# A change to a kernel

A Trainium2 kernel in raw Bass. Each change is traced through the code before it is run; then its result is given, and at the end why.

## The inputs

From the reference program:

~~~python
D_MODEL = 1024
BATCH = 1
SEQ = 1024
DEPTH = 2
CTX_LEN = 256
GRID_W = 64
N_MIXERS = 2
EPS = 1e-6
N_MOD = 6
POOL_WINDOWS = (2, 4, 8, 16)
POOL_GROUPS = 4
POOL_GROUP_DIM = D_MODEL // POOL_GROUPS
MLSTM_HEADS = 8
MLSTM_V_DIM = D_MODEL // MLSTM_HEADS
MLSTM_QK_DIM = MLSTM_V_DIM // 2
MLSTM_QK_WIDTH = MLSTM_HEADS * MLSTM_QK_DIM
MLSTM_V_WIDTH = MLSTM_HEADS * MLSTM_V_DIM
MLSTM_IN_WIDTH = 2 * MLSTM_QK_WIDTH + 2 * MLSTM_V_WIDTH + 4 * MLSTM_HEADS
MLSTM_CHUNK = 64
D_FF = ((8 * D_MODEL // 3 + 255) // 256) * 256
CONV_K = 3
N_POOL_LAYERS = (DEPTH + 1) // 2
N_MLSTM_LAYERS = DEPTH // 2
kernel_name = 'hybrid_pool_mlstm_dit_block'
_drawn_inputs = setup_inputs
def setup_inputs(seed: int = 0) -> dict:
    key = jax.random.key(seed)
    ks = jax.random.split(key, 20)
    nrm = jax.random.normal
    f32 = jnp.float32
    b_gate = jnp.concatenate([0.1 * nrm(ks[10], (N_MLSTM_LAYERS, 2 * MLSTM_HEADS), f32),
                              3.0 + 0.5 * nrm(ks[11], (N_MLSTM_LAYERS, 2 * MLSTM_HEADS), f32)], axis=-1)
    return {
        'x': nrm(ks[0], (BATCH, SEQ, D_MODEL), f32),
        'c': nrm(ks[1], (BATCH, D_MODEL), f32),
        'ctx': nrm(ks[2], (BATCH, CTX_LEN, D_MODEL), f32),
        'c_ctx': nrm(ks[3], (D_MODEL,), f32),
        'mod_w': nrm(ks[4], (DEPTH, D_MODEL, N_MOD * D_MODEL), f32) * D_MODEL ** -0.5,
        'mod_b': 0.02 * nrm(ks[5], (DEPTH, N_MOD * D_MODEL), f32),
        'norm_g': 1.0 + 0.05 * nrm(ks[6], (DEPTH, 4, D_MODEL), f32),
        'pool_w': nrm(ks[7], (N_POOL_LAYERS, POOL_GROUPS, POOL_GROUP_DIM, POOL_GROUP_DIM), f32) * POOL_GROUP_DIM ** -0.5,
        'pool_scale': 1.0 + 0.05 * nrm(ks[8], (N_POOL_LAYERS, D_MODEL), f32),
        'mlstm_w_in': nrm(ks[9], (N_MLSTM_LAYERS, D_MODEL, MLSTM_IN_WIDTH), f32) * D_MODEL ** -0.5,
        'mlstm_b_gate': b_gate,
        'mlstm_conv_w': nrm(ks[12], (N_MLSTM_LAYERS, CONV_K, CONV_K, 1, 2 * MLSTM_QK_WIDTH), f32) / CONV_K,
        'mlstm_conv_b': 0.02 * nrm(ks[13], (N_MLSTM_LAYERS, 2 * MLSTM_QK_WIDTH), f32),
        'mlstm_w_out': nrm(ks[14], (N_MLSTM_LAYERS, MLSTM_V_WIDTH, D_MODEL), f32) * MLSTM_V_WIDTH ** -0.5,
        'ffn_w_in': nrm(ks[15], (DEPTH, D_MODEL, 2 * D_FF), f32) * D_MODEL ** -0.5,
        'ffn_conv_w': nrm(ks[16], (DEPTH, CONV_K, CONV_K, 1, D_FF), f32) / CONV_K,
        'ffn_conv_b': 0.02 * nrm(ks[17], (DEPTH, D_FF), f32),
        'ffn_w_out': nrm(ks[18], (DEPTH, D_FF, D_MODEL), f32) * D_FF ** -0.5,
    }
def setup_inputs(seed=0):
    import zlib
    import numpy as np
    out = dict(_drawn_inputs(seed))
    spreads = {}
    factors = {'ctx': 2.817, 'mlstm_conv_b': 5.006, 'ffn_conv_b': 5.22}
    for name, (base, spread) in spreads.items():
        noise = np.random.default_rng([zlib.crc32(name.encode()), seed]).standard_normal(out[name].shape)
        drawn = base * np.exp(spread * noise) if base else spread * noise
        out[name] = jnp.asarray(drawn.astype(out[name].dtype))
    for name, factor in factors.items():
        out[name] = (out[name] * factor).astype(out[name].dtype)
    return out
~~~

## The kernel

This version passes the check below. Parts that the changes do not touch are left out, as marked.

~~~python
from contextlib import ExitStack
import numpy as np
import concourse.bass as bass
from concourse import mybir
F32 = mybir.dt.float32
F32R = mybir.dt.float32r
ALU = mybir.AluOpType
ACT = mybir.ActivationFunctionType
P = 128
D = 1024
KT = D // P
TX = 1024
TC = 256
GRID = {"x": (16, 64), "c": (1, 256)}
TOK = {"x": TX, "c": TC}
# ... lines 16 to 18 left out
CH = 128
# ... lines 20 to 22 left out
PAD = 8
WT = 3072
CREDIT = 2
# ... lines 26 to 28 left out
PM_MODB, PM_G, PM_PS, PM_MCV, PM_GB, PM_EPS = 0, 96, 160, 168, 248, 249
# ... lines 30 to 32 left out
        self.index, self.stream, self.layer = index, stream, layer
        self.T = TOK[stream]
        self.R, self.W = GRID[stream]
        self.chunks = max(1, self.T // 512)
        self.cw = self.T // self.chunks
        self.j0 = index * FT
        self.k0 = k0
        self.y0 = y0
        self.tap0 = tap0
        self.taps = taps_of(stream)
# ... lines 43 to 54 left out
def build(nc, a):
    with ExitStack() as ctx:
        sems = {}
        def sem(name):
            if name not in sems:
                sems[name] = ctx.enter_context(nc.semaphore(name))
            return sems[name]
        base = (nc.sbuf_base + 63) // 64 * 64
        def at(name, offset, shape, dt=F32):
            return nc.alloc_sbuf_tensor_at(name, shape, dt, offset=base + offset)
        H_HI, H_LO, Y_AT, RAW, W_HI, W_LO, WORK = 0, 32768, 65536, 98304, 122880, 147456, 172032
        SMALL = WORK + 32768
        hx_hi = at("hx_hi", H_HI, [P, KT, TX], F32R)
        hx_lo = at("hx_lo", H_LO, [P, KT, TX], F32R)
        y_x = at("y_x", Y_AT, [P, KT, TX])
# ... lines 70 to 74 left out
        y_c = at("y_c", H_LO + 16384, [P, KT, TC])
        res_c = at("res_c", H_LO + 24576, [P, KT, TC])
        raw = at("raw", RAW, [P, 2, WT])
        w_hi = at("w_hi", W_HI, [P, 2, WT], F32R)
        w_lo = at("w_lo", W_LO, [P, 2, WT], F32R)
        modw = at("modw", RAW, [P, 4, 2048])
        in_c = at("in_c", W_HI + 8192, [P, KT, TC])
        mix_in_c = at("mix_in_c", W_HI + 16384, [P, KT, TC])
        mix_out_c = at("mix_out_c", W_LO, [P, KT, TC])
        pool_w = at("pool_w", W_LO + 8192, [P, 4, 2, 256])
        inv_x = at("inv_x", W_LO + 16384, [P, 4, 64])
        inv_c = at("inv_c", W_LO + 16384 + 1024, [P, 4, 256])
        modrow = at("modrow", W_LO + 21504, [P, 512])
        acc = at("acc", WORK, [P, TX])
        prod = at("prod", WORK + 4096, [P, TX])
        a_hi = at("a_hi", WORK + 8192, [P, 2, TX], F32R)
        a_lo = at("a_lo", WORK + 16384, [P, 2, TX], F32R)
        sq = at("sq", WORK, [P, 2, TX])
# ... lines 93 to 99 stand in the diff
        mc_hi = at("mc_hi", WORK + 8192, [P, KT, TC], F32R)
        mc_lo = at("mc_lo", WORK + 16384, [P, KT, TC], F32R)
        k_c = at("k_c", WORK + 24576, [P, 4, TC])
        stage = at("stage", WORK + 28672, [P, 2, 384])
        NT = NCH * CH
        gates = at("gates", WORK, [P, NT])
        gtmp = at("gtmp", WORK + 5120, [P, NT])
        logf = at("logf", WORK + 10240, [P, NT])
        gcum = at("gcum", WORK + 15360, [P, NT])
# ... lines 109 to 126 left out
        masks = at("masks", WORK + 12288, [P, 2, CH])
# ... lines 128 to 131 left out
        def little(name, shape, dt=F32):
            t = at(name, small[0], shape, dt)
            small[0] += (4 * int(np.prod(shape[1:])) + 31) // 32 * 32
            return t
        prm = little("prm", [P, N_PRM])
        fcv = little("fcv", [P, 2 * FT, 10])
        modt = little("modt", [P, 2, 96])
        der = little("der", [P, 2, 2, 4, KT])
        c_in = little("c_in", [P, KT, 2])
        c_pad = little("c_pad", [P, KT, 32])
        ident = little("ident", [P, P])
        ones = little("ones", [P, P])
        dens = little("dens", [P, 3, HEADS])
        assert base + small[0] <= nc.SBUF_PARTITION_SIZE_BYTES
        ps = ctx.enter_context(nc.psum_tensor("ps", [P, 8, 512], F32))
        def scratch(name, shape):
            return nc.dram_tensor(name, shape, F32, kind="Internal").ap()
        x_scr = scratch("x_scr", (2, P, KT, TX))
        xc_scr = scratch("xc_scr", (P, KT, TC))
        hc_scr = scratch("hc_scr", (P, KT, TC))
        v_scr = scratch("v_scr", (NCH, P, 1024))
        o_scr = scratch("o_scr", (8, P, 1024))
        row_scr = scratch("row_scr", (2, 64, NT))
        al_scr = scratch("al_scr", (64, NCH))
        def bank(b0, T):
# ... lines 157 to 165 stand in the diff
            c0 = layer * 48 + sec * 8
            return modt[:, 0 if s == "x" else 1, c0:c0 + 8]
        def derived(layer, which, s, d):
            return der[:, layer, 0 if s == "x" else 1, which, d:d + 1]
        def shift(layer, which, s, d):
            c0 = layer * 48 + 24 * which + d
            return modt[:, 0 if s == "x" else 1, c0:c0 + 1]
        def prmc(c):
            return prm[:, c:c + 1]
        norms = {}
        for n, key in enumerate(["c_in", "x_in", "c_mix", "c_pre2", "x_mix", "x_pre2", "x_ffn0",
                                 "c_ffn", "c_pre1", "x_pre1", "x_mlstm", "x_pre2b", "x_out"]):
            norms[key] = n
        posts = {k: n for n, k in enumerate(["c_mix", "x_mix", "x_ffn0", "c_ffn", "x_mlstm", "x_out"])}
        pres = {k: n for n, k in enumerate(["c_pre2", "x_pre2", "c_pre1", "x_pre1", "x_pre2b"])}
        splits = {k: n for n, k in enumerate(["x_pre2", "c_pre1", "x_pre1", "x_pre2b"])}
# ... lines 182 to 195 left out
        for t in range(8):
# ... lines 197 to 200 left out
            for n in range(NCH):
                cw = w if n >= 2 else max(0, min(16, 3 * t + 3) - m0) * P
# ... lines 203 to 223 left out
        def _(sp):
# ... lines 225 to 234 left out
                sp.wait_ge(sem("lo_in"), K + 1)
# ... lines 236 to 249 left out
            sp.wait_ge(sem("w_in_used"), FT + CREDIT)
            sp.wait_ge(sem("x_out"), 16 * KT)
# ... lines 252 to 256 left out
            sp.wait_ge(sem("xc_out"), 16 * KT)
            sp.dma_start(res_c[:], xc_scr).then_inc(sem("resc_in"), 16)
            for t in range(12):
                K = K_MIN + t
                tile(K, a["mlstm_w"][t], K % 2)
                if K == K_GATE:
                    sp.wait_ge(sem("rows_ready"), 3)
                    for n, src in enumerate((gr, ga)):
                        sp.dma_start(row_scr[n], src[0:64, :]).then_inc(sem("rows_out"), 16)
                    sp.dma_start(al_scr, gend[0:64, 3, :]).then_inc(sem("rows_out"), 16)
                    sp.wait_ge(sem("rows_out"), 48)
                    for dr in range(2):
                        for par in range(2):
                            src = al_scr[32 * dr + par:32 * dr + 8:2, :]
# ... lines 271 to 277 left out
                    for u, (dr, n) in enumerate(units):
# ... lines 279 to 282 left out
                        if n >= 2:
                            for par in range(2):
                                rows = slice(32 * dr + par, 32 * dr + 8, 2)
                                src = row_scr[0, rows, n * CH:n * CH + CH]
                                sp.dma_start(dmat[:, u % 2, 4 * par:4 * par + 4, :],
                                             src.unsqueeze(0).broadcast_to([P, 4, CH])).then_inc(sem(f"row_in{u % 2}"), 16)
                                src = row_scr[1, rows, n * CH:n * CH + CH]
                                sp.dma_start(qa[64 * par:64 * par + 64, u % 2],
                                             src.unsqueeze(0).broadcast_to([64, 4, CH])).then_inc(sem(f"row_in{u % 2}"), 16)
# ... lines 292 to 298 left out
            sp.wait_ge(sem("x_out"), 32 * KT)
            sp.dma_start(res_x[:], x_scr[1]).then_inc(sem("res_in"), 16)
            the_rest(p2)
            sp.wait_ge(sem("w_in_used"), 3 * FT + CREDIT)
            sp.wait_ge(sem("x_out"), 48 * KT)
            sp.dma_start(res_x[:], x_scr[0]).then_inc(sem("res_in"), 16)
            for d in range(KT):
                sp.wait_ge(sem("post_done"), 8 * posts["x_out"] + d + 1)
                sp.dma_start(a["out"][:, d, :], y_x[:, d, :]).then_inc(sem("out_done"), 16)
            sp.wait_ge(sem("out_done"), 16 * KT)
        @block.tensor
        def _(pe):
            def triple(out, whi, wlo, hhi, hlo, first, last):
                pe.matmul(out, whi, hhi, start=first, stop=False)
# ... lines 313 to 328 stand in the diff
                    pe.wait_ge(sem(f"modw_in{q % 4}"), 16 * (q // 4 + 1))
                    for g in range(4):
                        mm = pe.matmul(ps[32 * g:32 * g + 32, 0, :], c_pad[:, k, :], modw[:, q % 4, 512 * g:512 * g + 512],
                                       start=(k == 0), stop=(k == KT - 1), tile_position=(0, 32 * g))
                    mm.then_inc(sem("modw_used"), 1)
                pe.wait_ge(sem("modrow_ready"), r + 1)
                if r >= 1:
                    pe.wait_ge(sem("mod_done"), r)
                for b in range(4):
                    mm = pe.transpose(ps[:, 2, P * b:P * b + P], modrow[:, P * b:P * b + P], ident[:])
                mm.then_inc(sem("modcol_ready"), 1)
            def mixer(s, first):
# ... lines 341 to 346 stand in the diff
                        pe.wait_ge(sem("mix_in_ready"), first + 2 * g + 2)
                    if first + d >= 2:
# ... lines 349 to 371 stand in the diff
                                            h_hi[:, k, cs], h_lo[:, k, cs], k == 0, k == KT - 1)
                        mm.then_inc(sem("g_done" if part == 0 else "w_in_used"), 1)
                def project_out(j, par):
                    s = (p.k0 + par) % 2
                    pe.wait_ge(sem("a_lo_ready"), j + (p.j0 + 1))
                    pe.wait_ge(sem("lo_out"), j + (p.k0 + 1 + CREDIT))
                    for d in range(KT):
                        pe.wait_ge(sem("y_added"), j * 8 + (8 * p.y0 + d + 7))
                        ws = slice(2048 + P * d, 2048 + P * d + P)
                        for c in range(p.chunks):
                            cs = slice(c * p.cw, c * p.cw + p.cw)
# ... lines 383 to 389 stand in the diff
                    project_in(i * 2 + 2, 0)
                    project_out(i * 2 + 1, 1)
                project_in(FT - 1, 1)
                project_out(FT - 2, 0)
                project_out(FT - 1, 1)
            pe.wait_ge(sem("const_in"), 7 * 16)
            pe.wait_ge(sem("ones_ready"), 1)
            pe.wait_ge(sem("cpad_ready"), 1)
            norm("c_in", TC)
            norm("x_in", TX)
            for r in range(3):
                mod_round(r)
            mixer("c", 0)
            norm("c_mix", TC)
            norm("c_pre2", TC)
            mod_round(3)
            mixer("x", KT)
            norm("x_mix", TX)
            mod_round(4)
            norm("x_pre2", TX)
            mod_round(5)
            p0, p1, p2 = PASSES
            ffn(p0, hx_hi, hx_lo, 8 * splits["x_pre2"])
# ... lines 413 to 416 left out
            norm("c_pre1", TC)
            norm("x_pre1", TX)
            pe.wait_ge(sem("pre_lo"), 8 * splits["c_pre1"] + 8)
            e = 0
            for t in range(8):
                K = K_MIN + t
                s = K % 2
                pe.wait_ge(sem("lo_in"), K + 1 + CREDIT)
                pe.wait_ge(sem("lo_out"), K + 1 + CREDIT)
# ... lines 426 to 438 stand in the diff
                    mm.then_inc(sem("qk_done"), 1)
                    if m >= 4:
                        if m >= 5:
                            pe.wait_ge(sem("kctap_done"), 2 * (m - 4))
                        for k in range(KT):
                            mm = triple(ps[:, 4, 0:TC], wcol(0, k, m, 1), wcol(1, k, m, 1), mc_hi[:, k, :], mc_lo[:, k, :],
                                        k == 0, k == KT - 1)
                        mm.then_inc(sem("kc_done"), 1)
                while e < len(evacs) and evacs[e][0] == t:
# ... lines 448 to 450 left out
                    hi, lo, t0 = (hx_hi, hx_lo, (n - 2) * CH) if n >= 2 else (mc_hi, mc_lo, n * CH)
                    out = ps[:, 5 + e % 3, 0:w]
                    for k in range(KT):
                        pe.matmul(out, hi[:, k, t0:t0 + CH], wcol(0, k, m0, w // P), start=(k == 0), stop=False)
                        pe.matmul(out, hi[:, k, t0:t0 + CH], wcol(1, k, m0, w // P), start=False, stop=False)
                        mm = pe.matmul(out, lo[:, k, t0:t0 + CH], wcol(0, k, m0, w // P), start=False, stop=(k == KT - 1))
                    mm.then_inc(sem("vo_done"), 1)
                    e += 1
            K, s = K_GATE, K_GATE % 2
            pe.wait_ge(sem("lo_in"), K + 1 + CREDIT)
            pe.wait_ge(sem("qtap_done"), 8 * 8)
            for part, (T, hi, lo) in enumerate(((512, hx_hi, hx_lo), (512, hx_hi, hx_lo), (TC, mc_hi, mc_lo))):
                t0 = 512 if part == 1 else 0
                for k in range(KT):
                    mm = triple(ps[:, part, 0:T], w_hi[:, s, P * k:P * k + P], w_lo[:, s, P * k:P * k + P],
                                hi[:, k, t0:t0 + T], lo[:, k, t0:t0 + T], k == 0, k == KT - 1)
            mm.then_inc(sem("gates_done"), 1)
            pe.wait_ge(sem("gates_ready"), 2)
            for n in range(NCH):
                for i, src in enumerate((gc_, gw, gem)):
                    b = 3 * n + i
                    mm = pe.transpose(ps[:, 4 + b // 8, 64 * (b % 8):64 * (b % 8) + 64], src[0:64, n * CH:n * CH + CH], ident[0:64, 0:64])
            mm.then_inc(sem("gcols_done"), 1)
            def k_tile(n, pair):
                return k_x[:, pair, (n - 2) * CH:(n - 1) * CH] if n >= 2 else k_c[:, pair, n * CH:(n + 1) * CH]
            def front(u):
# ... lines 477 to 481 left out
                for pair in range(4):
                    mm = pe.transpose(ps[:, 5, P * pair:P * pair + P], k_tile(n, pair), ident[:])
                mm.then_inc(sem("kt_done"), 1)
                if n >= 2:
# ... lines 486 to 491 left out
                    for pair in range(4):
                        for par in range(2):
                            r = slice(64 * par, 64 * par + 64)
                            t = slice((n - 2) * CH, (n - 1) * CH)
                            mm = pe.matmul(ps[:, par, P * pair:P * pair + P], k_x[r, pair, t], q_x[r, pair, t],
                                           start=True, stop=True)
                    mm.then_inc(sem("s_done"), 1)
            def back(u):
                dr, n = units[u]
                pe.wait_ge(sem(f"v_in{u % 2}"), 16 * (u // 2 + 1))
                if n >= 2:
# ... lines 503 to 508 left out
                    for h in range(HEADS):
                        pair, par = h // 2, h % 2
                        out = ps[:, 2 + h // 3, (P + 1) * (h % 3):(P + 1) * (h % 3 + 1)]
                        pe.matmul(out, dmat[:, u % 2, 4 * par + pair, :], vch[:, u % 2, h, :], start=True, stop=False)
                        mm = pe.matmul(out, qa[:, u % 2, pair, :], state[:, dr, h, :], start=False, stop=True)
# ... lines 514 to 517 left out
                for h in range(HEADS):
                    pair, par = h // 2, h % 2
                    out = ps[64 * par:64 * par + 64, 6 + pair // 3, (P + 1) * (pair % 3):(P + 1) * (pair % 3 + 1)]
                    mm = pe.matmul(out, kw[:, u % 2, 64 * h:64 * h + 64], vch[:, u % 2, h, :], start=True, stop=True)
                mm.then_inc(sem("unit_done"), 1)
            def turn(u):
# ... lines 524 to 530 left out
                for h in range(HEADS):
                    mm = pe.transpose(ps[:, h // 4, P * (h % 4):P * (h % 4) + P], tmp[:, i % 2, P * h:P * h + P], ident[:])
                mm.then_inc(sem("turned"), 1)
# ... lines 534 to 542 left out
            for t in range(3):
# ... lines 544 to 546 left out
                pe.wait_ge(sem("lo_in"), K + 1 + CREDIT)
                pe.wait_ge(sem("lo_out"), K + 1 + CREDIT)
                for d in range(KT):
                    pe.wait_ge(sem("y_added"), 8 * (2 * FT + t) + d + 7)
                    for c in range(2):
                        for k in ks:
                            ws = slice(1024 * (k - 3 * t) + P * d, 1024 * (k - 3 * t) + P * d + P)
                            gh, gl = g_hi[:, 4 * c:4 * c + 4, k, :], g_lo[:, 4 * c:4 * c + 4, k, :]
                            mm = triple(ps[:, 4 + 2 * (d % 2) + c, :], w_hi[:, s, ws], w_lo[:, s, ws], gh, gl,
                                        k == ks[0], k == ks[-1])
                    mm.then_inc(sem("mo_part"), 1)
# ... lines 558 to 562 left out
        def _(act):
            own = [0]
            def chain(ins):
                own[0] += 1
                ins.then_inc(sem("act_own"), 1)
            def own_done():
                act.wait_ge(sem("act_own"), own[0])
            def norm(key, T, src, ready):
                N = norms[key]
                for k in range(KT):
                    ready(k)
# ... lines 574 to 580 stand in the diff
                if r >= 1:
                    act.wait_ge(sem("modcol_ready"), r)
                act.activation(modrow[:], ps[:, 0, :], ACT.Copy).then_inc(sem("modrow_ready"), 1)
                act.wait_ge(sem("modcol_ready"), r + 1)
                view = ps[:, 2, :].rearrange("p (b g x) -> p g b x", b=4, g=4)
                for s in range(2):
                    ins = act.activation(modt[:, s, 16 * r:16 * r + 16].rearrange("p (g b) -> p g b", b=4),
                                         view[:, :, :, s], ACT.Copy)
                ins.then_inc(sem("mod_done"), 1)
            def mixer(s, first):
                T = TOK[s]
                src, dst = (mix_in_x, mix_out_x) if s == "x" else (mix_in_c, mix_out_c)
                act.wait_ge(sem("derived"), 1)
                for k in range(KT):
                    act.wait_ge(sem("pooled"), first + k + 1)
# ... lines 596 to 602 stand in the diff
                norm(f"{s}_mix", TOK[s], lambda k: dst[:, k, :], lambda k: act.wait_ge(sem("mix_out_ready"), first + k + 1))
            def norm_pre(key, s, src, post, dst=None, counter=None):
                def ready(k):
                    act.wait_ge(sem("post_done"), 8 * post + k + 1)
                    if dst is not None:
                        act.dma_start(dst[:, k, :], src[:, k, :]).then_inc(sem(counter), 16)
                norm(key, TOK[s], lambda k: src[:, k, :], ready)
            def pre_hi(key, s, layer, which, src, dst):
                n = pres[key]
                for k in range(KT):
                    act.wait_ge(sem("pre_t"), 8 * n + k + 1)
                    act.activation(dst[:, k, :], src[:, k, :], ACT.Identity, bias=shift(layer, which, s, k))\
                        .then_inc(sem("pre_hi"), 1)
            def hi_in(turn, used, slot):
                act.wait_ge(sem(f"raw_in{slot}"), turn)
                act.wait_ge(sem("w_in_used"), used)
                act.activation(w_hi[:, slot, 0:2048], raw[:, slot, 0:2048], ACT.Copy).then_inc(sem("hi_done"), 1)
            def hi_out(used, slot):
                act.wait_ge(sem("w_out_used"), used)
                act.activation(w_hi[:, slot, 2048:WT], raw[:, slot, 2048:WT], ACT.Copy).then_inc(sem("hi_done"), 1)
            def hi_tile(K):
# ... lines 624 to 627 left out
                act.activation(w_hi[:, slot, 0:2048], raw[:, slot, 0:2048], ACT.Copy).then_inc(sem("hi_done"), 1)
                act.activation(w_hi[:, slot, 2048:WT], raw[:, slot, 2048:WT], ACT.Copy).then_inc(sem("hi_done"), 1)
            def ffn(p):
                def tile(j, par, last=False):
                    act.wait_ge(sem("g_done"), j + (p.j0 + 1))
                    if not (isinstance(j, int) and j + p.j0 == 0):
                        act.wait_ge(sem("a_done"), j + p.j0)
# ... lines 635 to 642 left out
                    act.wait_ge(sem("tap_done"), j * len(p.taps) + (p.tap0 + len(p.taps)))
                    act.activation(acc[:, 0:p.T], acc[:, 0:p.T], ACT.Silu).then_inc(sem("silu_done"), 1)
                    act.wait_ge(sem("a_done"), j + (p.j0 + 1))
                    act.wait_ge(sem("w_out_used"), j + (p.j0 + 1))
                    act.activation(a_hi[:, par, 0:p.T], prod[:, 0:p.T], ACT.Copy).then_inc(sem("a_hi_ready"), 1)
# ... lines 648 to 658 left out
            norm("c_in", TC, lambda k: in_c[:, k, :], lambda k: act.wait_ge(sem("ctx_in"), 16))
# ... lines 660 to 666 left out
                act.wait_ge(sem("pre_t"), k + 1)
                act.activation(mix_in_c[:, k, :], in_c[:, k, :], ACT.Identity, bias=shift(0, 1, "c", k)).then_inc(sem("pre_hi"), 1)
            act.wait_ge(sem("pre_hi"), 8)
# ... lines 670 to 683 left out
            act.wait_ge(sem("w_in_used"), FT + CREDIT)
# ... lines 685 to 694 left out
            for t in range(8):
                hi_tile(K_MIN + t + 1)
                for m in range(3 * t, min(3 * t + 3, 8)):
                    cv = prm[:, PM_MCV + 10 * m:PM_MCV + 10 * m + 10]
                    dst = q_x[:, m, :] if m < 4 else k_x[:, m - 4, :]
                    act.wait_ge(sem("qk_done"), m + 1)
# ... lines 701 to 708 left out
                    act.wait_ge(sem("qtap_done"), 8 * (m + 1))
                    if m == 0:
                        act.wait_ge(sem("pre_lo"), 8 * splits["x_pre1"] + 8)
# ... lines 712 to 750 left out
            act.activation(gtmp[f, :], gtmp[f, :], ACT.Ln, bias=1.0).then_inc(sem("softplus"), 1)
# ... lines 752 to 754 left out
            act.activation(gem[r64, :], gmax[r64, :], ACT.Exp, scale=-1.0).then_inc(sem("gates_ready"), 1)
# ... lines 756 to 759 left out
            for b in range(4):
                w = min(512, 64 * 3 * NCH - 512 * b)
                act.activation(flat[:, 512 * b:512 * b + w], ps[:, 4 + b, 0:w], ACT.Copy).then_inc(sem("cols_ready"), 1)
            def turned(u):
                if u in sec_index:
                    i, c = sec_index[u], units[u][1] - 2
                    act.wait_ge(sem("turned"), i + 1)
                    act.activation(g_hi[:, c, :, :].rearrange("p h t -> p (h t)"), bank(0, 1024), ACT.Copy).then_inc(sem("ghi_ready"), 1)
# ... lines 768 to 781 left out
            norm("x_mlstm", TX, lambda k: y_x[:, k, :], lambda k: act.wait_ge(sem("y_added"), 8 * (2 * FT + 3) + k + 1))
            norm_pre("x_pre2b", "x", y_x, posts["x_mlstm"], x_scr[0], "x_out")
            pre_hi("x_pre2b", "x", 1, 1, y_x, hx_hi)
            ffn(p2)
            norm("x_out", TX, lambda k: y_x[:, k, :], lambda k: act.wait_ge(sem("y_added"), 8 * (p2.y0 + FT) + k + 1))
        @block.vector
        def _(dve):
            own = [0]
            def chain(ins):
                own[0] += 1
                ins.then_inc(sem("dve_own"), 1)
            def own_done():
                dve.wait_ge(sem("dve_own"), own[0])
# ... lines 795 to 803 stand in the diff
                Wp = W + 2 * PAD
                r = norm(f"{s}_in", T)
                z = zpad[:, 0:R * Wp].rearrange("p (r w) -> p r w", w=Wp)
                bufs = [b[:, 0:R * Wp].rearrange("p (r w) -> p r w", w=Wp) for b in (sum_a, sum_b)]
                inv = inv_x if s == "x" else inv_c
                chain(dve.memset(zpad[:], 0.0))
                for k in range(KT):
                    own_done()
                    chain(dve.tensor_tensor(z[:, :, PAD:PAD + W], grid(src[:, k, :], s), grid(r, s), ALU.mult))
                    own_done()
# ... lines 814 to 816 left out
                    for lv in range(levels):
                        lo, hi = PAD - reach[lv], PAD + W + reach[lv]
# ... lines 819 to 831 left out
            def derive(layer):
                dve.wait_ge(sem("mod_done"), 3 * (layer + 1))
                lc = slice(48 * layer, 48 * layer + 48)
                for s in range(2):
                    chain(dve.tensor_tensor(modt[:, s, lc], modt[:, s, lc], prm[:, PM_MODB + 48 * layer:PM_MODB + 48 * layer + 48], ALU.add))
                own_done()
                for s in ("x", "c"):
                    for i, sec in enumerate((1, 2, 4, 5)):
                        g = prm[:, PM_G + 32 * layer + 8 * i:PM_G + 32 * layer + 8 * i + 8]
                        out = der[:, layer, 0 if s == "x" else 1, i, :]
                        if i % 2 == 0:
                            ins = dve.scalar_tensor_tensor(out, mod(layer, sec, s), 1.0, g, ALU.add, ALU.mult)
                        else:
                            ins = dve.tensor_tensor(out, mod(layer, sec, s), g, ALU.mult)
                ins.then_inc(sem("derived"), 1)
# ... lines 847 to 872 stand in the diff
                    .then_inc(sem("lo_out"), 1)
            def lo_tile(K):
                lo_out(2 * K + 2, K % 2)
            def ffn(p, y):
                NTAP = len(p.taps)
                def conv(j, par):
                    s = (p.k0 + par) % 2
                    lo_out(j * 2 + (2 * p.k0 + 2), s)
                    cv = fcv[:, j + p.layer * FT, :]
                    g, ac = grid(bank(0, p.T), p.stream), grid(acc[:, 0:p.T], p.stream)
                    dve.wait_ge(sem("acc_ready"), j + (p.j0 + 1))
                    for i, (r, c) in enumerate(p.taps):
                        out, src = tap_views(ac, g, r, c, p.R, p.W)
                        if i:
                            dve.wait_ge(sem("tap_done"), j * NTAP + (p.tap0 + i))
                        t = tap_index(r, c)
                        dve.scalar_tensor_tensor(out, src, cv[:, t:t + 1], out, ALU.mult, ALU.add).then_inc(sem("tap_done"), 1)
                def gate(j):
                    dve.wait_ge(sem("silu_done"), j + (p.j0 + 1))
                    dve.wait_ge(sem("w_in_used"), j + (p.j0 + 1 + CREDIT))
                    if not (isinstance(j, int) and j + p.j0 == 0):
                        dve.wait_ge(sem("a_lo_ready"), j + p.j0)
                    dve.tensor_tensor(prod[:, 0:p.T], acc[:, 0:p.T], bank(2, p.T), ALU.mult).then_inc(sem("a_done"), 1)
                def add(j, par):
                    for d in range(KT):
                        if d < 7:
                            dve.wait_ge(sem("y_part"), j * 7 + (7 * p.j0 + d + 1))
                        else:
                            dve.wait_ge(sem("w_out_used"), j + (p.j0 + 1 + CREDIT))
                        dve.wait_ge(sem("y_added"), j * 8 + (8 * p.y0 + d + 1))
                        dve.tensor_tensor(y[:, d, :], y[:, d, :], bank(4 + 2 * (d % 2), p.T), ALU.add).then_inc(sem("y_added"), 1)
# ... lines 904 to 906 left out
                with dve.Fori(0, FT // 2 - 1) as i:
                    conv(i * 2 + 1, 1)
                    add(i * 2, 0)
                    gate(i * 2 + 1)
                    conv(i * 2 + 2, 0)
                    add(i * 2 + 1, 1)
                    gate(i * 2 + 2)
                conv(FT - 1, 1)
                add(FT - 2, 0)
                gate(FT - 1)
                add(FT - 1, 1)
            p0, p1, p2 = PASSES
            for name, n in (("sq_used", 2), ("w_in_used", 2), ("w_out_used", 2), ("lo_in", 2), ("lo_out", 2), ("y_added", 8)):
                dve.sem_inc(sem(name), n)
            dve.memset(ones[:], 1.0).then_inc(sem("ones_ready"), 1)
            dve.memset(c_pad[:], 0.0).then_inc(sem("cpad_zero"), 1)
            dve.wait_ge(sem("const_in"), 7 * 16)
            pool("c", in_c, mix_in_c)
# ... lines 925 to 944 stand in the diff
                for m in range(3 * t, min(3 * t + 3, 8)):
                    cv = prm[:, PM_MCV + 10 * m:PM_MCV + 10 * m + 10]
                    dve.wait_ge(sem("qacc_ready"), m + 1)
                    for i, (r, c) in enumerate(taps_of("x")):
                        out, src = tap_views(grid(acc[:], "x"), grid(bank(2 * (m % 2), TX), "x"), r, c, *GRID["x"])
                        if i:
                            dve.wait_ge(sem("qtap_done"), 8 * m + i)
                        tt = tap_index(r, c)
                        dve.scalar_tensor_tensor(out, src, cv[:, tt:tt + 1], out, ALU.mult, ALU.add).then_inc(sem("qtap_done"), 1)
                    if m >= 4:
                        dve.wait_ge(sem("kcacc_ready"), m - 3)
                        for i, (r, c) in enumerate(taps_of("c")):
                            out, src = tap_views(grid(acc_c[:], "c"), grid(ps[:, 4, 0:TC], "c"), r, c, *GRID["c"])
# ... lines 958 to 960 left out
                            dve.scalar_tensor_tensor(out, src, cv[:, tt:tt + 1], out, ALU.mult, ALU.add).then_inc(sem("kctap_done"), 1)
# ... lines 962 to 965 left out
            dve.wait_ge(sem("lo_out"), K_GATE + 1 + CREDIT)
# ... lines 967 to 996 left out
            dve.tensor_tensor(gr[r64, :], gcum[r64, :], gmax[r64, :], ALU.subtract).then_inc(sem("rows_ready"), 1)
# ... lines 998 to 1001 left out
            def chunks(t_):
# ... lines 1003 to 1034 left out
            def back(u):
                dr, n = units[u]
                if n >= 2:
# ... lines 1038 to 1052 left out
                    if u in sec_index:
# ... lines 1054 to 1056 left out
                        dst = tmp[:, si % 2, :]
                    else:
                        dst = hs[:, n - 2, :]
                    dst = dst.rearrange("p (h v) -> p h v", v=P)
# ... lines 1061 to 1068 left out
                for h in range(HEADS):
                    pair, par = h // 2, h % 2
# ... lines 1071 to 1074 left out
            def turned(u):
                if u in sec_index:
                    i, c = sec_index[u], units[u][1] - 2
                    dve.wait_ge(sem("ghi_ready"), i + 1)
                    dve.tensor_tensor(g_lo[:, c].rearrange("p h t -> p (h t)"), bank(0, 1024),
                                      g_hi[:, c].rearrange("p h t -> p (h t)").bitcast(F32), ALU.subtract).then_inc(sem("glo_ready"), 1)
# ... lines 1081 to 1087 left out
            turned(len(units) - 1)
            for t in range(3):
                lo_tile(K_MOUT + t)
                for d in range(KT):
                    dve.wait_ge(sem("mo_part"), 8 * t + d + 1)
                    dve.wait_ge(sem("y_added"), 8 * (2 * FT + t) + d + 1)
                    b_ = bank(4 + 2 * (d % 2), TX)
# ... lines 1095 to 1102 stand in the diff
        def _(pool):
            def lo_in(count, slot):
                pool.wait_ge(sem("hi_done"), count)
                pool.tensor_tensor(w_lo[:, slot, 0:2048], raw[:, slot, 0:2048], w_hi[:, slot, 0:2048].bitcast(F32), ALU.subtract)\
                    .then_inc(sem("lo_in"), 1)
            def lo_tile(K):
                lo_in(2 * K + 1, K % 2)
            def ffn(p):
                def tile(j, par, last=False):
                    if not last:
                        lo_in(j * 2 + (2 * p.k0 + 3), (p.k0 + par + 1) % 2)
                    pool.wait_ge(sem("a_hi_ready"), j + (p.j0 + 1))
# ... lines 1115 to 1126 left out
            clear(p0, y_x, lambda: pool.wait_ge(sem("pre_lo"), 8))
            ffn(p0)
            lo_tile(p1.k0)
            for k in range(KT):
                pool.wait_ge(sem("hc_hi"), k + 1)
                pool.tensor_tensor(hc_lo[:, k, :], res_c[:, k, :], hc_hi[:, k, :].bitcast(F32), ALU.subtract).then_inc(sem("hc_split"), 1)
# ... lines 1133 to 1136 left out
            for u, (dr, n) in enumerate(units):
# ... lines 1138 to 1146 left out
                for v in ([u - 1] if u < len(units) - 1 else [u - 1, u]):
                    if v in sec_index:
# ... lines 1149 to 1151 left out
                        pool.tensor_tensor(tmp[:, i % 2, :], tmp[:, i % 2, :], hs[:, c, :], ALU.add).then_inc(sem("both"), 1)
                        pool.wait_ge(sem("both"), i + 1)
                        pool.wait_ge(sem("o_in"), 16 * (i + 1))
                        pool.tensor_tensor(tmp[:, i % 2, :], tmp[:, i % 2, :], och[:], ALU.mult).then_inc(sem("gated"), 1)
# ... lines 1156 to 1158 left out
            clear(p2, y_x, lambda: pool.wait_ge(sem("pre_lo"), 8 * splits["x_pre2b"] + 8))
# ... lines 1160 to 1169 left out
        both = np.concatenate([np.asarray(w).reshape(9, -1), np.asarray(b)[None]], 0)
# ... lines 1171 to 1194 left out
    tiles = list(wm[:, :WT].reshape(KT, P, 8, 384).transpose(2, 1, 0, 3).reshape(8, P, WT))
# ... lines 1196 to 1214 left out
~~~

## The check

Each version is built for the chip and then run in the instruction-level simulator with its race detector on. The run must end, and the outputs must be finite and agree with the reference within bounds. A version can fail by a data race, a semaphore race, a deadlock, NaN or inf, wrong values, a read of memory that it has not written, or a refusal by the build. The simulator fills memory that was never written with NaN and refuses most reads of bytes that still belong to an earlier tile.

## Change 1, to the kernel above

~~~diff
--- before.py
+++ after.py
@@ -93,7 +93,7 @@
         zpad = at("zpad", WORK + 8192, [P, 1280])
         sum_a = at("sum_a", WORK + 13312, [P, 1280])
         sum_b = at("sum_b", WORK + 18432, [P, 1280])
-        rstd = [at("rstd0", WORK + 24576, [P, TX]), at("rstd1", WORK + 28672, [P, TX])]
+        rstd = [at("rstd0", WORK + 24576, [P, TX // 4]), at("rstd1", WORK + 25600, [P, TX // 4])]
         q_x = at("q_x", Y_AT, [P, 4, TX])
         k_x = at("k_x", Y_AT + 16384, [P, 4, TX])
         acc_c = at("acc_c", WORK + 4096, [P, TC])
@@ -157,9 +157,7 @@
             v = ps[:, b0:b0 + 2, :].rearrange("p b n -> p (b n)")
             return v[:, 0:T]
         def ssq(T):
-            return ps[:, 1:4:2, :] if T == TX else ps[:, 1, 0:T]
-        def halves(ap, T):
-            return ap.rearrange("p (b n) -> p b n", n=512) if T == TX else ap
+            return ps[:, 1, 0:T // 4]
         def grid(ap, s):
             return ap.rearrange("p (r w) -> p r w", w=GRID[s][1])
         def mod(layer, sec, s):
@@ -313,16 +311,20 @@
                 pe.matmul(out, whi, hlo, start=False, stop=False)
                 return pe.matmul(out, wlo, hhi, start=False, stop=last)
             def norm(key, T):
-                N = norms[key]
+                N, w = norms[key], T // 4
                 if N >= 1:
                     pe.wait_ge(sem("std_ready"), N)
                 for k in range(KT):
                     pe.wait_ge(sem("sq_ready"), 8 * N + k + 1)
-                    for c in range(max(1, T // 512)):
-                        w = min(512, T)
-                        mm = pe.matmul(ps[:, 1 + 2 * c, 0:w], ones[:], sq[:, k % 2, c * w:c * w + w],
-                                       start=(k == 0), stop=(k == KT - 1), skip_group_check=True)
+                    for g in range(4):
+                        mm = pe.matmul(ps[32 * g:32 * g + 32, 1, 0:w], ones[:, 0:32], sq[:, k % 2, g * w:g * w + w],
+                                       start=(k == 0), stop=(k == KT - 1), tile_position=(0, 32 * g))
                     mm.then_inc(sem("sq_used"), 1)
+                pe.wait_ge(sem("rstd_ready"), N + 1)
+                for g in range(4):
+                    mm = pe.matmul(bank(6, T)[:, g * w:g * w + w], ones[32 * g:32 * g + 1, :],
+                                   rstd[N % 2][32 * g:32 * g + 1, 0:w], start=True, stop=True, tile_position=(32 * g, 0))
+                mm.then_inc(sem("r_ready"), 1)
             def mod_round(r):
                 for k in range(KT):
                     q = KT * r + k
@@ -341,6 +343,7 @@
                 T = TOK[s]
                 src = mix_in_x if s == "x" else mix_in_c
                 w = min(512, T)
+                span = T // w
                 for d in range(KT):
                     g, mo = d // 2, d % 2
                     if mo == 0:
@@ -349,23 +352,37 @@
                         pe.wait_ge(sem("mix_out_ready"), first + d - 1)
                     for c in range(max(1, T // 512)):
                         for ki in range(2):
-                            mm = pe.matmul(ps[:, 4 + 2 * (d % 2) + c, 0:w], pool_w[:, g, ki, P * mo:P * mo + P],
+                            mm = pe.matmul(ps[:, 4 + span * (d % 2) + c, 0:w], pool_w[:, g, ki, P * mo:P * mo + P],
                                            src[:, 2 * g + ki, c * w:c * w + w], start=(ki == 0), stop=(ki == 1))
                     mm.then_inc(sem("mix_done"), 1)
             def ffn(p, h_hi, h_lo, pre_base):
-                def project_in(j, par, first=False):
+                def project_first():
+                    s = p.k0 % 2
+                    pe.wait_ge(sem("lo_in"), p.k0 + 1 + CREDIT)
+                    if p.tap0:
+                        pe.wait_ge(sem("tap_done"), p.tap0)
+                        pe.wait_ge(sem("a_done"), p.j0)
+                    for k in range(KT):
+                        if pre_base is not None:
+                            pe.wait_ge(sem("pre_lo"), pre_base + k + 1)
+                        for part in range(2):
+                            for c in range(p.chunks):
+                                cs = slice(c * p.cw, c * p.cw + p.cw)
+                                ws = slice(1024 * part + P * k, 1024 * part + P * k + P)
+                                mm = triple(ps[:, 2 * part + c, 0:p.cw], w_hi[:, s, ws], w_lo[:, s, ws],
+                                            h_hi[:, k, cs], h_lo[:, k, cs], k == 0, k == KT - 1)
+                            if k == KT - 1:
+                                mm.then_inc(sem("g_done" if part == 0 else "w_in_used"), 1)
+                def project_in(j, par):
                     s = (p.k0 + par) % 2
                     pe.wait_ge(sem("lo_in"), j + (p.k0 + 1 + CREDIT))
                     for part in range(2):
                         if part == 0:
-                            if not (first and p.tap0 == 0):
-                                pe.wait_ge(sem("tap_done"), j * len(p.taps) + p.tap0)
-                        elif not (first and p.j0 == 0):
+                            pe.wait_ge(sem("tap_done"), j * len(p.taps) + p.tap0)
+                        else:
                             pe.wait_ge(sem("a_done"), j + p.j0)
                         for c in range(p.chunks):
                             for k in range(KT):
-                                if first and part == 0 and c == 0 and pre_base is not None:
-                                    pe.wait_ge(sem("pre_lo"), pre_base + k + 1)
                                 cs = slice(c * p.cw, c * p.cw + p.cw)
                                 ws = slice(1024 * part + P * k, 1024 * part + P * k + P)
                                 mm = triple(ps[:, 2 * part + c, 0:p.cw], w_hi[:, s, ws], w_lo[:, s, ws],
@@ -383,7 +400,7 @@
                             mm = triple(ps[:, 4 + 2 * (d % 2) + c, 0:p.cw], w_hi[:, s, ws], w_lo[:, s, ws],
                                         a_hi[:, par, cs], a_lo[:, par, cs], True, True)
                         mm.then_inc(sem("y_part" if d < 7 else "w_out_used"), 1)
-                project_in(0, 0, True)
+                project_first()
                 with pe.Fori(0, FT // 2 - 1) as i:
                     project_in(i * 2 + 1, 1)
                     project_out(i * 2, 0)
@@ -426,13 +443,20 @@
                 def wcol(part, k, m0, n):
                     c0 = 384 * k + P * (m0 - 3 * t)
                     return (w_hi if part == 0 else w_lo)[:, s, c0:c0 + P * n]
-                for m in range(3 * t, min(3 * t + 3, 8)):
-                    if m >= 2:
-                        pe.wait_ge(sem("qtap_done"), 8 * (m - 1))
+                if t == 0:
+                    for k in range(KT):
+                        pe.wait_ge(sem("pre_lo"), 8 * splits["x_pre1"] + k + 1)
+                        for m in range(2):
+                            for c in range(2):
+                                mm = triple(ps[:, 2 * m + c, :], wcol(0, k, m, 1), wcol(1, k, m, 1),
+                                            hx_hi[:, k, 512 * c:512 * c + 512], hx_lo[:, k, 512 * c:512 * c + 512],
+                                            k == 0, k == KT - 1)
+                            if k == KT - 1:
+                                mm.then_inc(sem("qk_done"), 1)
+                for m in range(max(2, 3 * t), min(3 * t + 3, 8)):
+                    pe.wait_ge(sem("qtap_done"), 8 * (m - 1))
                     for c in range(2):
                         for k in range(KT):
-                            if m == 0 and c == 0:
-                                pe.wait_ge(sem("pre_lo"), 8 * splits["x_pre1"] + k + 1)
                             mm = triple(ps[:, 2 * (m % 2) + c, :], wcol(0, k, m, 1), wcol(1, k, m, 1),
                                         hx_hi[:, k, 512 * c:512 * c + 512], hx_lo[:, k, 512 * c:512 * c + 512],
                                         k == 0, k == KT - 1)
@@ -574,7 +598,7 @@
                     act.wait_ge(sem("sq_used"), 8 * N + k + 1)
                     act.activation(sq[:, k % 2, 0:T], src(k), ACT.Square).then_inc(sem("sq_ready"), 1)
                 act.wait_ge(sem("sq_used"), 8 * N + 8 + CREDIT)
-                act.activation(halves(rstd[N % 2][:, 0:T], T), ssq(T), ACT.Sqrt, bias=prmc(PM_EPS), scale=1.0 / D)\
+                act.activation(rstd[N % 2][:, 0:T // 4], ssq(T), ACT.Sqrt, bias=prmc(PM_EPS), scale=1.0 / D)\
                     .then_inc(sem("std_ready"), 1)
             def mod_round(r):
                 act.wait_ge(sem("modw_used"), KT * (r + 1))
@@ -596,7 +620,7 @@
                     act.activation(src[:, k, :], src[:, k, :], ACT.Copy, scale=derived(0, 0, s, k)).then_inc(sem("mix_in_ready"), 1)
                 for d in range(KT):
                     act.wait_ge(sem("mix_done"), first + d + 1)
-                    act.activation(dst[:, d, :], bank(4 + 2 * (d % 2), T), ACT.Copy, scale=prmc(PM_PS + d))\
+                    act.activation(dst[:, d, :], bank(4 + max(1, T // 512) * (d % 2), T), ACT.Copy, scale=prmc(PM_PS + d))\
                         .then_inc(sem("mix_out_ready"), 1)
             def norm_mix(s, first):
                 dst = mix_out_x if s == "x" else mix_out_c
@@ -795,9 +819,9 @@
             def norm(key, T):
                 N = norms[key]
                 dve.wait_ge(sem("std_ready"), N + 1)
-                chain(dve.reciprocal(rstd[N % 2][:, 0:T], rstd[N % 2][:, 0:T]))
-                own_done()
-                return rstd[N % 2][:, 0:T]
+                dve.reciprocal(rstd[N % 2][:, 0:T // 4], rstd[N % 2][:, 0:T // 4]).then_inc(sem("rstd_ready"), 1)
+                dve.wait_ge(sem("r_ready"), N + 1)
+                return bank(6, T)
             def pool(s, src, dst):
                 T = TOK[s]
                 R, W = GRID[s]
@@ -847,26 +871,27 @@
                 dve.wait_ge(sem("derived"), layer + 1)
             def post(key, s, layer, which, y, x, out, ready=None):
                 r = norm(key, TOK[s])
-                for d in range(KT):
-                    chain(dve.scalar_tensor_tensor(y[:, d, :], y[:, d, :], derived(layer, which, s, d), r, ALU.mult, ALU.mult))
-                if ready is not None:
-                    ready()
-                for d in range(KT):
-                    dve.wait_ge(sem("dve_own"), own[0] - KT + 1 + d)
-                    dve.tensor_tensor(out[:, d, :], y[:, d, :], x[:, d, :], ALU.add).then_inc(sem("post_done"), 1)
-            def pre_t(key, s, layer, which, src, stored=None):
+                for d in range(KT + 1):
+                    if d < KT:
+                        chain(dve.scalar_tensor_tensor(y[:, d, :], y[:, d, :], derived(layer, which, s, d), r, ALU.mult, ALU.mult))
+                    if d >= 1:
+                        if d == 1 and ready is not None:
+                            ready()
+                        dve.wait_ge(sem("dve_own"), own[0] - (1 if d < KT else 0))
+                        dve.tensor_tensor(out[:, d - 1, :], y[:, d - 1, :], x[:, d - 1, :], ALU.add).then_inc(sem("post_done"), 1)
+            def pre(key, s, layer, which, src, hi=None, lo=None, stored=None):
+                n = pres[key]
                 r = norm(key, TOK[s])
                 if stored is not None:
                     dve.wait_ge(sem(stored[0]), stored[1])
-                for d in range(KT):
-                    dve.scalar_tensor_tensor(src[:, d, :], src[:, d, :], derived(layer, which, s, d), r, ALU.mult, ALU.mult)\
-                        .then_inc(sem("pre_t"), 1)
-            def pre_lo(key, s, layer, which, src, hi, lo):
-                n = pres[key]
-                for d in range(KT):
-                    dve.wait_ge(sem("pre_hi"), 8 * n + d + 1)
-                    dve.scalar_tensor_tensor(lo[:, d, :], src[:, d, :], shift(layer, which, s, d), hi[:, d, :].bitcast(F32),
-                                             ALU.add, ALU.subtract).then_inc(sem("pre_lo"), 1)
+                for d in range(KT + 1):
+                    if d < KT:
+                        dve.scalar_tensor_tensor(src[:, d, :], src[:, d, :], derived(layer, which, s, d), r, ALU.mult, ALU.mult)\
+                            .then_inc(sem("pre_t"), 1)
+                    if d >= 1 and lo is not None:
+                        dve.wait_ge(sem("pre_hi"), 8 * n + d)
+                        dve.scalar_tensor_tensor(lo[:, d - 1, :], src[:, d - 1, :], shift(layer, which // 2, s, d - 1),
+                                                 hi[:, d - 1, :].bitcast(F32), ALU.add, ALU.subtract).then_inc(sem("pre_lo"), 1)
             def lo_out(count, slot):
                 dve.wait_ge(sem("hi_done"), count)
                 dve.tensor_tensor(w_lo[:, slot, 2048:WT], raw[:, slot, 2048:WT], w_hi[:, slot, 2048:WT].bitcast(F32), ALU.subtract)\
@@ -925,20 +950,17 @@
             pool("x", y_x, mix_in_x)
             derive(0)
             post("c_mix", "c", 0, 1, mix_out_c, in_c, in_c)
-            pre_t("c_pre2", "c", 0, 2, in_c, ("xc_out", 16 * KT))
+            pre("c_pre2", "c", 0, 2, in_c, stored=("xc_out", 16 * KT))
             post("x_mix", "x", 0, 1, mix_out_x, y_x, y_x)
-            pre_t("x_pre2", "x", 0, 2, y_x, ("x_out", 16 * KT))
-            pre_lo("x_pre2", "x", 0, 1, y_x, hx_hi, hx_lo)
+            pre("x_pre2", "x", 0, 2, y_x, hx_hi, hx_lo, ("x_out", 16 * KT))
             ffn(p0, y_x)
             post("x_ffn0", "x", 0, 3, y_x, res_x, y_x, lambda: dve.wait_ge(sem("res_in"), 16))
             derive(1)
             ffn(p1, y_c)
             post("c_ffn", "c", 0, 3, y_c, res_c, y_c, lambda: dve.wait_ge(sem("resc_in"), 16))
-            pre_t("c_pre1", "c", 1, 0, y_c)
-            pre_lo("c_pre1", "c", 1, 0, y_c, mc_hi, mc_lo)
-            pre_t("x_pre1", "x", 1, 0, y_x, ("x_out", 32 * KT))
+            pre("c_pre1", "c", 1, 0, y_c, mc_hi, mc_lo)
             dve.wait_ge(sem("pre_lo"), 8 * splits["c_pre1"] + 8)
-            pre_lo("x_pre1", "x", 1, 0, y_x, hx_hi, hx_lo)
+            pre("x_pre1", "x", 1, 0, y_x, hx_hi, hx_lo, ("x_out", 32 * KT))
             lo_tile(K_MIN)
             for t in range(8):
                 lo_tile(K_MIN + t + 1)
@@ -1095,8 +1117,7 @@
                     ins = dve.tensor_copy(y_x[:, d, :], b_) if t == 0 else dve.tensor_tensor(y_x[:, d, :], y_x[:, d, :], b_, ALU.add)
                     ins.then_inc(sem("y_added"), 1)
             post("x_mlstm", "x", 1, 1, y_x, res_x, y_x, lambda: dve.wait_ge(sem("res_in"), 32))
-            pre_t("x_pre2b", "x", 1, 2, y_x, ("x_out", 48 * KT))
-            pre_lo("x_pre2b", "x", 1, 1, y_x, hx_hi, hx_lo)
+            pre("x_pre2b", "x", 1, 2, y_x, hx_hi, hx_lo, ("x_out", 48 * KT))
             ffn(p2, y_x)
             post("x_out", "x", 1, 3, y_x, res_x, y_x, lambda: dve.wait_ge(sem("res_in"), 48))
         @block.gpsimd
~~~

### Trace

1. The hunks, in order.
- `rstd`: two `[P, 256]` tensors at WORK+24576 and WORK+25600.
- `ssq(T)`: now `ps[:, 1, 0:T // 4]`; `halves` goes.
- PE `norm`: four column tiles into bank 1, then a wait on `rstd_ready`, four K=1 matmuls into `bank(6, T)`, and an increment of `r_ready`.
- PE `mixer`: `span`, so the context stream uses banks 4 and 5.
- `ffn`: `project_first`, k outermost, banks 0 to 3.
- mLSTM t=0: m=0 and m=1 interleaved, banks 0 to 3.
- ACT: Sqrt on T//4 columns; the mixer's bank index.
- DVE `norm`: reciprocal increments `rstd_ready`, waits on `r_ready`, returns PSUM.
- `post`, `pre`: loops merged; call sites follow.

2. Sum of squares. `ps[32 * g:32 * g + 32, 1, 0:w]` with `ones[:, 0:32]` gives 32 equal rows per g, and g covers tokens g*w to g*w+w-1. For TX w=256, for TC w=64. All 128 partitions are written before ACT reads `ssq`. Does `start` for g=1 clear the sum of g=0? The Trainium skill's PSUM page makes the zero region a bank times the quadrants written, and each g has its own quadrant. The k=1..7 accumulation is intact. Rewriting bank 1 for norm N waits for `std_ready` N, so ACT has read the previous sum.

3. `rstd` bytes. Each tensor is 1024 bytes, ending at WORK+25600 and WORK+26624. `k_c` at WORK+24576 covers both. The last norm before `k_c` is x_pre1 (N=9, `rstd1`); PE reads it before any `qk_done`, and `k_c` belongs to m>=4. The next Sqrt, N=10, follows the whole mLSTM section. The space closes. Reuse at N+2: ACT waits for `sq_used`, incremented by PE after its broadcast of N.

4. Broadcast values. The lhsT `ones[32g:32g+1, :]` is [1,128], the rhs `rstd[32g:32g+1, 0:w]` is [1,w], so the output is [128,w], holding the reciprocal of segment g on every partition. `ones` is filled before `ones_ready`, for which PE waits. The operands start at 0, 32, 64 and 96, matching `tile_position=(32 * g, 0)`. The values are right.

5. Broadcast targets. `bank(6, T)` flattens banks 6 and 7. For TC, g=0..3 write columns 0:64, 64:128, 128:192, 192:256, all in bank 6. For TX, g=0 and 1 write bank 6, g=2 and 3 bank 7. All write partitions 0 to 127. Do different row tiles meet in one bank? Row groups 0 and 32 differ, so these matmuls may run concurrently. The PSUM page says different row tiles cannot access one bank at the same time and software must synchronise them; such writes into one bank and quadrant raise the collision at four fp32 columns or more. Here there are 64 or 256. Between the four calls there is no wait; only the last carries `then_inc(sem("r_ready"), 1)`. Completion in order does not stop overlap. The existing score matmuls, on rows `64 * par`, send each row tile to its own bank with `ps[:, par, ...]`. Nothing separates these writes.

6. Can banks 6 and 7 be overwritten while DVE reads r? c_in to x_in: PE waits for `rstd_ready` 2, which DVE issues after pool c, where the last product is followed by `own_done()`. Mixer c uses banks 4 and 5, and ACT waits for `derived`, which follows pool x. Mixer x, d=1, writes 6 and 7: it needs `mix_in_ready` 10. ACT's printed context loop waits for `pre_t` up to 8, the last read of c_pre2; the call of ACT's mixer x is left out, so its place after that loop is not shown. Where it follows, the bank is free.

7. Mixer c, d=7 now uses bank 5, and mixer x, d=0, writes banks 4 and 5 after `mix_out_ready` 7 only. Is c's d=7 still being read? PE runs `norm("c_mix", TC)` in between, and its squares wait for `mix_out_ready` 8. Closed.

8. FFN outputs use banks 4 to 7. For p1, `project_out` needs `a_lo_ready`, behind `a_done`, which DVE issues after post x_ffn0. For p0 and p2, DVE's `pre` ends before `conv`. At the other end, norm x_ffn0 waits for `rstd_ready`, issued after DVE's last add. These close.

9. `project_first`: k=0 starts four groups in four banks, k=7 stops them; `g_done` follows banks 0 and 1, `w_in_used` banks 2 and 3. p0 has no previous user in this function; p1 and p2 wait for `tap_done` and `a_done`. Bank 2 is also read by ACT in `mod_round(5)`; ACT's order there is left out. Bank 1 is free because `rstd_ready` follows ACT's Sqrt.

10. mLSTM t=0: k=0..7 waits for `pre_lo` base+1..base+8; at k=7 `qk_done` becomes 1, then 2. Then m=2 waits for `qtap_done` 8; t=1 runs 3,4,5 and t=2 runs 6,7. Value evacuations in banks 5 to 7 come after `pre_lo` base+8, so r is no longer read.

11. `post`: with own=n on entry, d=0 makes n+1; d=1 makes n+2 and waits for n+1; d=7 makes n+8 and waits for n+7; d=8 waits for n+8. Each add has its product. `pre`: at d=1 it issues `pre_t` 2 and waits for `pre_hi` 8n+1, which ACT can give after `pre_t` 1. At d=8 it waits for 8n+8. `which // 2` maps 2 to 1 and 0 to 0, as the old arguments had. For c_pre2 `lo` is None, so only products run.

12. New cycles. PE waits for `rstd_ready` N+1; DVE needs `std_ready` N+1, from PE's own earlier sums. PE's norm x_in waits behind pool c, which needs only `r_ready` 1. Norm c_mix waits behind derive(0), which needs `mod_done` 3, issued before on PE and ACT. No cycle appears in the printed lines. DVE takes one tensor from PSUM per instruction, which is legal.

13. Arithmetic and semaphores hold. The fault met first is at the first norm, c_in: four row tiles write bank 6 on the same quadrants, unsynchronised. It lies in every norm. The remaining doubt is whether the simulator models TensorE writes from different row tiles as a conflict. The forecast is a PSUM bank conflict.

Verdict before the run: it fails with a data race (chance of passing: 40 in 100).

### Result

The version failed with a data race.

~~~text
PsumBankConflict: PSUM bank conflict (core 0): PE WRITE(ps) and the earlier PE WRITE(ps) both use PSUM bank 6, partitions 0-31, and nothing orders them: the earlier instruction is PE instruction #33 and engine PE is only synchronized with PE instructions through #32. PSUM collision: two Tensor Engine matmuls from different row tiles (stationary operands at SBUF partitions 0 and 32, tiling mode 32x128) write the same PSUM bank quadrant (partitions 0-127 and 0-127) without ordering. The PE array runs different row tiles of one tiling mode concurrently; on trn2 this is NRT error 1004 (PSUM_COLLISION) at 4 or more fp32 columns per matmul and silently wrong sums at 1-2 columns.
Prior Instruction I-579 :  PE Matmult wait:S[rstd_ready]>=1 out=[dt.float32@ps_set+3072:[[4096, 128], [1, 64]]] in=[dt.float32@rstd0_78_set:[[256, 1], [1, 64]], dt.float32@ones_119_set:[[128, 1], [1, 128]]] start_tensor_calc=True stop_tensor_calc=True tile_size=(32, 128) tile_position=(0, 0) 
Current Instruction I-580 :  PE Matmult out=[dt.float32@ps_set+3136:[[4096, 128], [1, 64]]] in=[dt.float32@rstd0_78_set+8192:[[256, 1], [1, 64]], dt.float32@ones_119_set+4096:[[128, 1], [1, 128]]] start_tensor_calc=True stop_tensor_calc=True tile_size=(32, 128) tile_position=(32, 0) 
~~~

## Trying a fix

Step 5 found this fault. I-579 and I-580 are the g=0 and g=1 broadcasts of `norm`, row tiles 0 and 32, both in bank 6. The repair must order each broadcast after its predecessor's completion, so every one increments `r_ready`, the next waits for that count, and DVE waits for all four.

~~~diff
--- before.py
+++ after.py
@@ -323,7 +323,9 @@
                 pe.wait_ge(sem("rstd_ready"), N + 1)
                 for g in range(4):
+                    if g >= 1:
+                        pe.wait_ge(sem("r_ready"), 4 * N + g)
                     mm = pe.matmul(bank(6, T)[:, g * w:g * w + w], ones[32 * g:32 * g + 1, :],
                                    rstd[N % 2][32 * g:32 * g + 1, 0:w], start=True, stop=True, tile_position=(32 * g, 0))
-                mm.then_inc(sem("r_ready"), 1)
+                    mm.then_inc(sem("r_ready"), 1)
             def mod_round(r):
                 for k in range(KT):
@@ -821,5 +823,5 @@
                 dve.wait_ge(sem("std_ready"), N + 1)
                 dve.reciprocal(rstd[N % 2][:, 0:T // 4], rstd[N % 2][:, 0:T // 4]).then_inc(sem("rstd_ready"), 1)
-                dve.wait_ge(sem("r_ready"), N + 1)
+                dve.wait_ge(sem("r_ready"), 4 * N + 4)
                 return bank(6, T)
             def pool(s, src, dst):
~~~

Each wait at 4N+g follows the increment of broadcast g-1, so no two row tiles share a bank unordered. The next norm's g=0 follows `rstd_ready`, which DVE issues only after seeing 4N+4. The count ends at 52 with no new semaphore. The remaining risk is a second fault hidden behind the first, most likely where `project_first` or mixer x reuses banks and the ACT lines are left out. The printed chains favour a pass. Chance of passing: 83 in 100.

The patched version passed the check.

The pass confirms that the waits on `r_ready` separate the row tiles; it was not run on a chip. The patch cures the fault and gives up any overlap among the four broadcasts. The cause's "must order each broadcast after its predecessor's completion" is too strong: in the x norms g=1 writes bank 6 and g=2 bank 7, so that wait is more order than the banks need.

## Why change 1 failed

The deciding rule is in the Trainium skill's PSUM page: different row tiles of one tiling mode may not write one bank × quadrant at the same time, disjoint columns included, and software must order them. Before the change these lines were safe because there was no broadcast by matmul: `rstd` held the value on every partition, and DVE read it there. By the same page a chip would be affected too (not run).

The trace in hindsight. Step 5 decided it, with the score matmuls' separate banks as contrast. Step 9's "k=0 starts four groups in four banks" is too wide: it holds for p0 and p2, while p1, with T = 256 and one chunk, starts two groups, in banks 0 and 2; nothing in the verdict rests on it. Step 11's counts `pre_t` 2 and `pre_t` 1 leave out the base 8n: they are 8n+2 and 8n+1, and every call with `lo` has n of at least 1. The result settles step 13's doubt, whether the simulator models row-tile conflicts: it does. Step 6 left the place of ACT's mixer x open and step 9 the order around `mod_round(5)`; both rested on left-out lines. The patched version keeps those accesses, and its pass shows no fault there in the simulator.

To carry over. When two matmuls run on different row tiles of the array in one tiling mode, check that they write no PSUM bank × quadrant in common or that a wait or an explicit drain orders the later one after the earlier one's completion; disjoint columns of one bank × quadrant do not separate them.
